# Normalized input projections feeding mLSTM and sparse attention branches, merged and projected

A Trainium2 kernel in Tile, and a series of changes to it. Each change is traced through the code, then its result is given.

The kernel normalizes four 128-token blocks of x, transposes them on the PE, and keeps the result as a high and a low float32r part, `hTh` and `hTl`, so that each product is built from three float32r passes. In the opening phase `stats` computes a block's scaling factor, `normed` applies it on the vector engine, `turned` transposes into PSUM, `high` and `low` write the two parts, and `some_of` accumulates the small projections in one bank per block. Later phases run Winograd-style matrix products, compressed and block attention, an mLSTM branch, and the final merge, projection and norm. ACT and DVE instructions up to `P6` of the first winograd call, and the PE's in the opening phase, are held to program order, while semaphores derived from the tiles' reads and writes order the engines against each other. PSUM banks come from four tags: three `pp`, two `ps`, two `pt` and one `po`.

## The kernel

This version passes the check below. Parts that the changes do not touch are left out, as marked.

~~~python
from collections import deque
import numpy as np
import concourse.bacc as _bacc
import concourse.bass as bass
import concourse.tile as tile
from concourse import mybir
from concourse._compat import with_exitstack
from concourse.bass_utils import run_bass_kernel_spmd
F32 = mybir.dt.float32
F32R = mybir.dt.float32r
I32 = mybir.dt.int32
AF = mybir.ActivationFunctionType
OP = mybir.AluOpType
AX = mybir.AxisListType.X
T = 512
D = 1024
NT = T // 128
ND = D // 128
EPS = 1e-6
BIG = 1e30
NEGINF = -3.0e38
FILL = 3
START_FILL = 12
LAG = 3
NORM_FILL = 30
MQ, MK, MV, MO, MZ, MI = 0, 1024, 2048, 3072, 4096, 5120
NQ, NKC, NVC, NKS, NVS, NKW, NVW = 5128, 5640, 5768, 5896, 6024, 6152, 6280
NG, NZ, GA, GB = 6408, 6432, 6944, 7968
NCMP = 31
CI, CTRI, CROT, CCAUS, CDM, CCM, CC01, CINV, CEND = np.cumsum(
    [0, 128, 128, 128, 512, 128, 128, 128, 8]
).tolist()
def _constants():
    c = np.zeros((128, CEND), np.float32)
    p = np.arange(128)
    c[:, CI : CI + 128] = np.eye(128)
    c[:, CTRI : CTRI + 128] = p[:, None] <= p[None, :]
    for base in (0, 64):
        for i in range(8):
# ... lines 40 to 52 left out
def build(
    ctx, tc, x, positions, norm_g, w_in, conv_q_w, conv_q_b, conv_k_w, conv_k_b, b_igate,
    b_fgate, mh_norm_g, cmp_pos_k, cmp_w1_k, cmp_w2_k, cmp_pos_v, cmp_w1_v, cmp_w2_v,
    b_nsa_gate, w_branch_a, w_branch_b, w_out, final_norm_g, consts, out,
):
    nc = tc.nc
    ordered = {"act", "dve"}
    class Engine:
        def __init__(self, eng, name):
            self.eng, self.name = eng, name
        def __getattr__(self, op):
            fn = getattr(self.eng, op)
            def call(*args, **kw):
                ins = fn(*args, **kw)
                if self.name in ordered:
                    tc.keep_in_program_order(ins)
                return ins
            return call
    keep = tc.keep_in_program_order
    pe, pool = Engine(nc.tensor, "pe"), nc.gpsimd
    act, dve = Engine(nc.scalar, "act"), Engine(nc.vector, "dve")
    A = act.activation
    pers = ctx.enter_context(tc.tile_pool(name="pers", bufs=1))
    wp = ctx.enter_context(tc.tile_pool(name="wp", bufs=2))
    dram = ctx.enter_context(tc.tile_pool(name="dram", bufs=1, space=bass.MemoryType.DRAM))
    psum = ctx.enter_context(tc.tile_pool(name="psum", bufs=2, space=bass.MemoryType.PSUM))
    def bank(tag, bufs):
        return psum.tile([128, 512], F32, name=tag, tag=tag, bufs=bufs)
    PP = lambda: bank("pp", 3)
    PS = lambda: bank("ps", 2)
    PT = lambda: bank("pt", 2)
    PO = lambda: bank("po", 1)
    def f(ap):
        return ap.bitcast(F32)
    cpos = pers.tile([128, 32], F32, name="cpos")
    li = pers.tile([128, NT, 4], F32, name="li")
    lf = pers.tile([128, NT, 4], F32, name="lf")
    Fc = pers.tile([128, NT, 4], F32, name="Fc")
    rotR = pers.tile([128, 128], F32R, name="rotR")
    cst = pers.tile([128, CEND], F32, name="cst")
    ident = cst[:, CI : CI + 128]
    mhalf = pers.tile([128, 4], F32, name="mhalf")
    pool.memset(mhalf, -0.5)
    def rsqrt(pl, v, n, tag):
        r = pl.tile([128, n], F32, name=tag + "r", tag=tag + "r")
        t = pl.tile([128, n], F32, name=tag + "t", tag=tag + "t")
        pool.tensor_tensor(r, v, mhalf[:, :n], OP.pow)
        dve.tensor_tensor(t, v, r, OP.mult)
        dve.tensor_tensor(t, t, r, OP.mult)
        dve.tensor_scalar(t, t, -0.5, 1.5, OP.mult, OP.add)
        dve.tensor_tensor(r, r, t, OP.mult)
        return r
    def split(src, hi, lo, eng="a"):
        if eng == "a":
            A(hi, src, AF.Copy)
        elif eng == "p":
            pool.tensor_scalar(hi, src, 1.0, 1.0, OP.mult, OP.mult)
        else:
            dve.tensor_copy(hi, src)
        dve.tensor_tensor(lo, src, f(hi), OP.subtract)
    wv = w_in[0].rearrange("(k p) c -> p k c", p=128)
    def weights(src, eng="a"):
        nk, n = src.shape[1], src.shape[2]
        raw = wp.tile([128, nk, n], F32, name="wr", tag="wr", bufs=3)
        nc.sync.dma_start(raw, src)
        hi = wp.tile([128, nk, n], F32R, name="wh", tag="wh", bufs=4)
        lo = wp.tile([128, nk, n], F32R, name="wl", tag="wl", bufs=4)
        split(raw, hi, lo, eng)
        return hi, lo
    def wcols(c0):
        return weights(wv[:, :, c0 : c0 + 128])
    def wwide(view, c0):
        ws = [weights(view[:, k : k + 4, c0 : c0 + 256]) for k in (0, 4)]
        return (lambda k: ws[k // 4][0][:, k % 4, :]), (lambda k: ws[k // 4][1][:, k % 4, :])
    def mm3(ps, lh, ll, rh, rl, ks, start=True, stop=True):
        n = len(ks)
        for i, k in enumerate(ks):
            a, b, c, d = lh(k), ll(k), rh(k), rl(k)
            pe.matmul(ps, a, c, start=start and i == 0, stop=False)
            pe.matmul(ps, a, d, start=False, stop=False)
            pe.matmul(ps, b, c, start=False, stop=stop and i == n - 1)
    class Stream:
        def __init__(self, ahead):
            self.ahead, self.jobs, self.ready, self.cur = ahead, deque(), deque(), None
        def add(self, load, gen):
            self.jobs.append((load, gen))
        def fetch(self):
            while self.jobs and len(self.ready) < self.ahead:
                load, gen = self.jobs.popleft()
                self.ready.append((load(), gen))
# ... lines 143 to 154 left out
        def run(self, jobs=1):
            for _ in range(jobs):
                self.step(1)
                while self.cur is not None:
                    self.step(1)
        def drain(self):
            while self.cur is not None or self.jobs or self.ready:
                self.step(1)
    def passes(ps, lh, ll, rh, rl, nk):
        for k in range(nk):
            a, b, c, d = lh(k), ll(k), rh(k), rl(k)
            pe.matmul(ps, a, c, start=k == 0, stop=False)
            yield
            pe.matmul(ps, a, d, start=False, stop=False)
            yield
            pe.matmul(ps, b, c, start=False, stop=k == nk - 1)
            if k < nk - 1:
                yield
# ... lines 173 to 188 left out
    def gate_ab(base, j):
        def post(ps):
            s = np0.tile([128, T], F32, name="sg", tag="sg", bufs=2)
            A(s, ps, AF.Tanh, scale=0.5)
            nc.sync.dma_start(gD[base, j], s)
        cols(base + j * 128, post)
    prm = pers.tile([128, 8, 11], F32, name="prm")
    gates = pers.tile([128, NT, 24], F32, name="gates")
    sel = pers.tile([128, 4], F32R, name="sel")
    cs = pers.tile([128, NT, 4], F32, name="cs")
    em = pers.tile([128, NT, 4], F32, name="em")
    lfs = pers.tile([128, NT, 4], F32, name="lfs")
    hTh = pers.tile([128, ND, T], F32R, name="hTh", tag="hTh")
    hTl = pers.tile([128, ND, T], F32R, name="hTl", tag="hTl")
    ghl = pers.tile([128, T], F32R, name="ghl")
    gate = pers.tile([128, NT, D], F32, name="gate", tag="gate")
    vD = dram.tile([128, NT, D], F32, name="vD")
    gD = {
        (b, j): dram.tile([128, T], F32, name=f"gD{b}_{j}") for b in (GA, GB) for j in range(ND)
    }
    nsa0 = tc.tile_pool(name="nsa0", bufs=1)
    np0 = nsa0.__enter__()
    vsw = np0.tile([128, NT, 2, 2, 2, 64], F32R, name="vsw")
    Ct = np0.tile([128, T], F32, name="Ct")
    St = np0.tile([128, T], F32, name="St")
    gp = np0.tile([128, NT, 32], F32, name="gp")
    tiny = np0.tile([128, 640], F32, name="tiny")
    posT = tiny[:, 256:260]
    wrp = tc.tile_pool(name="wrp", bufs=1, reuse_waits="tile")
    wr_ = wrp.__enter__()
    pairs = {(0, 0): "R0", (1, 0): "R1", (0, 1): "R2", (1, 1): "R3"}
    def quarter(view, i, j):
        qs = [wr_.tile([128, 2, 512], F32, name="R", tag=pairs[i, j], bufs=2) for _ in range(2)]
        for n, q in enumerate(qs):
            ks = slice(i * 4 + n * 2, i * 4 + n * 2 + 2)
            nc.sync.dma_start(q, view[:, ks, j * 512 : j * 512 + 512])
        return qs
    def next_matrix():
        pairs[0, 0], pairs[1, 0] = pairs[1, 0], pairs[0, 0]
    def quarters(view, order=((0, 0), (1, 0), (0, 1), (1, 1))):
        return {ij: quarter(view, *ij) for ij in order}
    vview = wv[:, :, MV : MV + D]
    def hilo(qs):
        out = []
        for q in qs:
            hi = wp.tile([128, 2, 512], F32R, name="wh", tag="wh", bufs=4)
            lo = wp.tile([128, 2, 512], F32R, name="wl", tag="wl", bufs=4)
            split(q, hi, lo)
            out.append((hi, lo))
        return out
    with tc.tile_pool(name="ph0", bufs=2, side="right") as p0, tc.tile_pool(
        name="small", bufs=1, side="right"
    ) as sp:
        SW = 288
        xts = [p0.tile([128, D], F32, name="xt", tag="xt", bufs=4) for _ in range(NT)]
        raw = sp.tile([128, ND, SW], F32, name="sraw")
        grow = p0.tile([128, D], F32, name="grow", bufs=1)
        keep(nc.scalar.dma_start(grow[96:97, :], norm_g))
        act.preload_act_table_set("natural_log_exp_and_others")
        ordered.add("pe")
        zero = p0.tile([128, 384], F32R, name="zero", bufs=1)
        dve.memset(f(zero), 0.0)
        dve.memset(grow[:96, :], 0.0)
        idle = PO()
        def warm(n):
            for _ in range(n):
                pe.matmul(idle[:, :256], zero[:, :128], zero[:, 128:], start=True, stop=True)
        warm(9)
        for hs in (slice(0, 512), slice(512, D)):
            nc.sync.dma_start(xts[0][:, hs], x[0, 0:128, hs])
        nc.sync.dma_start(cst[:, :CTRI], consts[:, :CTRI])
        nc.sync.dma_start(xts[1], x[0, 128:256, :])
        for k in (0, 4):
            ks = slice(k, k + 4)
            nc.sync.dma_start(raw[:, ks, 0:128], wv[:, ks, NVS : NVS + 128])
            nc.sync.dma_start(raw[:, ks, 128:280], wv[:, ks, NVW : NVW + 152])
            nc.sync.dma_start(raw[:, ks, 280:288], wv[:, ks, MI : MI + 8])
        for tb in range(2, NT):
            nc.sync.dma_start(xts[tb], x[0, tb * 128 : (tb + 1) * 128, :])
        one = p0.tile([128, 128], F32, name="one", bufs=1)
        pool.memset(one, 1.0)
        gB = []
        for hf in range(2):
            ps = PS()
            pe.matmul(ps, one[:97], grow[:97, hf * 512 : hf * 512 + 512], start=True, stop=True)
            gB.append(ps)
        warm(6)
        shi = sp.tile([128, ND, SW], F32R, name="shi")
        slo = sp.tile([128, ND, SW], F32R, name="slo")
        def small_hi(k, eng):
            ks = slice(k, k + 2)
            if eng == "a":
                A(shi[:, ks], raw[:, ks], AF.Copy)
            else:
                keep(pool.tensor_scalar(shi[:, ks], raw[:, ks], 1.0, 1.0, OP.mult, OP.mult))
        def small_lo(k):
            ks = slice(k, k + 2)
            dve.tensor_tensor(slo[:, ks], raw[:, ks], f(shi[:, ks]), OP.subtract)
        ssq = p0.tile([128, NT + 1], F32, name="ssq", bufs=1)
        rs = []
        def squares(tb):
            sq = p0.tile([128, D], F32, name="sq", tag="sq", bufs=1)
            for n in range(1 if tb else 2):
                hs = slice(0, D) if tb else slice(n * 512, n * 512 + 512)
                part = ssq[:, NT * n + tb : NT * n + tb + 1]
                A(sq[:, hs], xts[tb][:, hs], AF.Square, accum_out=part, scale=D**-0.5)
        def factor(tb):
            v = p0.tile([128, 1], F32, name="v", tag="v", bufs=4)
            r = p0.tile([128, 1], F32, name="r", tag="r", bufs=4)
            rs.append(r)
            keep(pool.tensor_scalar(v, ssq[:, tb : tb + 1], EPS, None, OP.add))
            if tb == 0:
                keep(pool.tensor_tensor(v, v, ssq[:, NT : NT + 1], OP.add))
            keep(pool.tensor_tensor(r, v, mhalf[:, 0:1], OP.pow))
        def stats(tb):
            squares(tb)
            factor(tb)
        bif = sp.tile([128, 8], F32, name="bif")
        bng = sp.tile([128, 24], F32, name="bng")
        for j in (0, 1):
            for base in (GA, GB):
                gate_ab(base, j)
        def evacuate(tb, ps):
            pv = ps[:, 0:256].rearrange("p (b g d) -> p b g d", b=2, g=2)
            for b in range(2):
                split(pv[:, b], vsw[:, tb, b, :, 0, :], vsw[:, tb, b, :, 1, :])
            dve.tensor_tensor(gp[:, tb, 0:24], ps[:, 256:280], bng, OP.add)
            dve.tensor_tensor(gp[:, tb, 24:32], ps[:, 280:288], bif, OP.add)
        stats(0)
        blk = [slice(tb * 128, tb * 128 + 128) for tb in range(NT)]
        banks = {}
        def normed(tb, hf):
            hs = slice(hf * 512, hf * 512 + 512)
            xv = xts[tb][:, hs]
            dve.scalar_tensor_tensor(xv, xv, rs[tb][:, 0:1], gB[hf], OP.mult, OP.mult)
        def turned(tb, hf, bank):
            for k in range(4):
                o = hf * 512 + k * 128
                pe.transpose(bank[:, k * 128 : (k + 1) * 128], xts[tb][:, o : o + 128], ident)
            banks[tb, hf] = bank.rearrange("p (k t) -> p k t", k=4)
        def high(tb, hf):
            A(hTh[:, hf * 4 : hf * 4 + 4, blk[tb]], banks[tb, hf], AF.Copy)
        def whole(tb, hf):
            q = gate[:, tb // 2 * 2 + hf].rearrange("p (k t) -> p k t", k=4)
            A(q[:, :, tb % 2 * 128 : tb % 2 * 128 + 128], banks[tb, hf], AF.Copy)
        def low(tb, hf):
            ks = slice(hf * 4, hf * 4 + 4)
            dve.tensor_tensor(
                hTl[:, ks, blk[tb]], banks[tb, hf], f(hTh[:, ks, blk[tb]]), OP.subtract
            )
        sums = {}
        def some_of(tb, kind, ks, stop=False):
            ks = list(ks)
            start = tb not in sums
            if start:
                sums[tb] = PP()
            for k in ks:
                l = (hTl if kind == "lh" else hTh)[:, k, blk[tb]]
                r = (slo if kind == "hl" else shi)[:, k, :]
                pe.matmul(
                    sums[tb][:, :SW], l, r, start=start and k == ks[0], stop=stop and k == ks[-1]
                )
        lo4, hi4 = range(4), range(4, 8)
        normed(0, 0)
        turned(0, 0, PT())
        warm(3)
        normed(0, 1)
        turned(0, 1, PT())
        stats(1)
        small_hi(0, "p")
        high(0, 0)
        high(0, 1)
        small_hi(2, "a")
        warm(4)
        low(0, 0)
        normed(1, 0)
        turned(1, 0, PP())
        some_of(0, "hh", lo4)
        normed(1, 1)
        turned(1, 1, idle)
        low(0, 1)
        small_hi(6, "p")
        high(1, 0)
        high(1, 1)
        small_hi(4, "a")
        small_lo(0)
        small_lo(2)
        low(1, 0)
        low(1, 1)
        some_of(0, "lh", lo4)
        some_of(1, "hh", lo4)
        some_of(0, "hh", hi4)
        some_of(0, "lh", hi4)
        some_of(1, "hh", hi4)
        some_of(0, "hl", lo4)
        some_of(1, "hl", lo4)
        some_of(1, "lh", lo4)
        some_of(1, "lh", hi4)
        whole(0, 0)
        whole(0, 1)
        stats(2)
        small_lo(6)
        small_lo(4)
        some_of(0, "hl", (6, 7, 4, 5), stop=True)
        some_of(1, "hl", (6, 7, 4, 5), stop=True)
        whole(1, 0)
        whole(1, 1)
        stats(3)
        nc.sync.dma_start(bif[:, 0:4], b_igate[0].partition_broadcast(128))
        nc.sync.dma_start(bif[:, 4:8], b_fgate[0].partition_broadcast(128))
        nc.sync.dma_start(bng, b_nsa_gate[0].partition_broadcast(128))
        for hf in range(2):
            normed(2, hf)
            turned(2, hf, PT())
        three = idle, PS()
        for hf in range(2):
            normed(3, hf)
            turned(3, hf, three[hf])
        vq = quarters(vview, ((0, 0), (1, 0)))
        for tb in (2, 3):
            for hf in range(2):
                high(tb, hf)
                low(tb, hf)
            if tb == 2:
                evacuate(0, sums[0])
        w1 = hilo(vq[0, 0])
        evacuate(1, sums[1])
        for tb in (3, 2):
            for hf in (1, 0):
                whole(tb, hf)
        for tb in (2, 3):
            some_of(tb, "hh", lo4)
            some_of(tb, "hl", lo4)
            some_of(tb, "hh", hi4)
            some_of(tb, "hl", hi4)
            some_of(tb, "lh", lo4)
            some_of(tb, "lh", hi4, stop=True)
        ordered.discard("pe")
        evacuate(2, sums[2])
        stream.fetch()
        vq.update(quarters(vview, ((0, 1), (1, 1))))
        evacuate(NT - 1, sums[3])
        sp.tile([128, 120], F32, name="pad")
    wino = tc.tile_pool(name="wino", bufs=1, reuse_waits="tile")
    wn = wino.__enter__()
    parts = {
        k: (wn.tile([128, 4, 256], F32R, name=k + "h"), wn.tile([128, 4, 256], F32R, name=k + "l"))
# ... lines 436 to 440 left out
    def token_sums():
# ... lines 442 to 448 left out
        yield
        split(c, *parts["S2"])
        split(a, *parts["S3"])
        yield
        split(b, *parts["S1"])
        split(d, *parts["S4"])
    def plus(dst, a, b, held=lambda ins: ins):
        for d, x, y in zip(dst, a, b):
            held(dve.tensor_tensor(d, x, y, OP.add))
        return dst
    def product(banks, k, ws, start=True, tbs=(0, 1), cs=slice(0, 512)):
        ah, al = parts[k]
        for tb in tbs:
            ts = slice(tb * 128, tb * 128 + 128)
            for c in range(4):
                wh, wl = (w[:, c % 2, cs] for w in ws[c // 2])
                first, last = start and c == 0, c == 3
                m = lambda l, r, first=False, last=False: pe.matmul(
                    banks[tb][:, cs], l, r, start=first, stop=last, skip_group_check=True
                )
                m(ah[:, c, ts], wh, first)
                m(ah[:, c, ts], wl)
                m(al[:, c, ts], wh, False, last)
    WS = lambda: [wn.tile([128, 2, 512], F32, name="T", tag="T", bufs=4) for _ in range(2)]
    def winograd(qs, target, sink, between=(), w1=None):
        between = dict(between)
        def keep(banks, tag):
            out = []
            for tb, b in enumerate(banks):
                t = wn.tile([128, 512], F32, name=tag, tag=f"{tag}{tb}")
                A(t, b, AF.Copy)
                out.append(t)
            return out
        def finish(j, half, banks, kept, op):
            for i in range(2):
                tb = half * 2 + i
                t = target(j, tb)
                dve.tensor_tensor(t, banks[i], kept[i], op)
                sink(j, tb, t)
        def do(name):
            for fn in between.get(name, ()):
                fn()
        b11, b21, b12, b22 = qs[0, 0], qs[1, 0], qs[0, 1], qs[1, 1]
        X = [PS() for _ in range(2)]
        product(X, "A11", w1 or hilo(b11))
        do("P1")
        a = keep(X, "ka")
        Z = [PP() for _ in range(2)]
        w2 = hilo(b21)
# ... lines 498 to 508 left out
        do("P6")
        z = keep(X, "kz")
        w7 = hilo(t3)
        t4 = plus(t2, t2, b21)
        product(X, "S3", w7, False)
        do("P7")
        w = keep(X, "kw")
        w4 = hilo(t4)
        t1 = plus(WS(), b11, b12)
# ... lines 518 to 521 left out
        Y = [PT() for _ in range(2)]
# ... lines 523 to 527 left out
    def staged(j, tb):
        return wn.tile([128, 512], F32, name="cq", tag="cq", bufs=2)
    def part(j, tb):
        return gate[:, tb, j * 512 : j * 512 + 512]
    def v_out(j, tb, t):
        if t.space == bass.MemoryType.PSUM:
            c = staged(j, tb)
            A(c, t, AF.Copy)
            t = c
        nc.sync.dma_start(vD[:, tb, j * 512 : j * 512 + 512], t)
    def o_out(j, tb, t):
        A(part(j, tb), t, AF.Tanh, scale=0.5)
    zt = []
    def z_out(j, tb, t):
        if not zt:
            zt.append(wn.tile([128, D], F32, name="zt", tag="zt"))
        u = zt[0][:, tb % 2 * 512 : tb % 2 * 512 + 512]
        A(u, t, AF.Tanh, scale=0.5)
        dve.scalar_tensor_tensor(u, u, 1.0, t, OP.add, OP.mult)
        g = part(j, tb)
        dve.scalar_tensor_tensor(g, g, 1.0, u, OP.add, OP.mult)
    def params():
        nc.sync.dma_start(cst[:, CTRI:], consts[:, CTRI:])
        rows = wn.tile([128, D], F32, name="zt", tag="zt")[:11]
        crow = tiny[:32, 384:512]
        pi = tiny[:4, 512:640].bitcast(I32)
        nc.sync.dma_start(pi, positions[0].rearrange("(a b) -> a b", a=4))
        nc.sync.dma_start(crow[0:16, :], cmp_pos_k[0].rearrange("(a b) d -> a (b d)", b=2))
        nc.sync.dma_start(crow[16:32, :], cmp_pos_v[0].rearrange("(a b) d -> a (b d)", b=2))
        r0 = 0
        for a in (conv_q_w, conv_q_b, conv_k_w, conv_k_b, mh_norm_g):
            src = a[0] if len(a.shape) == 3 else a
            nc.sync.dma_start(rows[r0 : r0 + src.shape[0], :], src)
            r0 += src.shape[0]
        yield
        pool.tensor_scalar(rotR, cst[:, CROT : CROT + 128], 1.0, 1.0, OP.mult, OP.mult)
        ps = PP()
        for k in range(8):
# ... lines 566 to 574 left out
    def angles():
        ang = tiny[:, 0:64].rearrange("p (i b j) -> p i b j", i=2, b=NT)
        kk = tiny[:, 64:128].rearrange("p (i b j) -> p i b j", i=2, b=NT)
        sc = tiny[:, 128:192].rearrange("p (i b j) -> p i b j", i=2, b=NT)
        inv = cst[:, CINV : CINV + 8]
        for i in range(2):
            dve.tensor_tensor(
# ... lines 582 to 585 left out
        MAGIC = 12582912.0
# ... lines 587 to 596 left out
        pads = wn.tile([128, D], F32, name="zt", tag="zt")
# ... lines 598 to 602 left out
        for g in range(2):
            for o in (0, 8):
                dve.tensor_copy(cpad[:, :, g, o : o + 8], sc[:, 1])
                dve.tensor_copy(spad[:, :, g, o : o + 8], sc[:, 0])
        A(gates, gp[:, :, 0:24], AF.Tanh, scale=0.5)
        dve.tensor_scalar(gates, gates, 0.5, 0.5, OP.mult, OP.add)
        dve.tensor_copy(li, gp[:, :, 24:28])
        fa = tiny[:, 260:276].rearrange("p (b h) -> p b h", b=NT)
        fe = tiny[:, 276:292].rearrange("p (b h) -> p b h", b=NT)
        fz = tiny[:, 292:308].rearrange("p (b h) -> p b h", b=NT)
        fq = tiny[:, 308:324].rearrange("p (b h) -> p b h", b=NT)
        A(fa, gp[:, :, 28:32], AF.Abs)
        A(fe, fa, AF.Exp, scale=-1.0)
        dve.tensor_scalar(fz, fe, 2.0, None, OP.add)
# ... lines 617 to 623 left out
        dve.tensor_tensor(fz, fa, fz, OP.mult)
        dve.scalar_tensor_tensor(lf, gp[:, :, 28:32], 0.0, fz, OP.min, OP.subtract)
        yield
        for src, dst in ((cpad, Ct), (spad, St)):
# ... lines 628 to 632 left out
            A(dst, ps, AF.Copy)
    sums = token_sums()
    step = lambda: next(sums, None)
    job = stream.run
    more = params()
    load = lambda: next(more)
    turn = angles()
    winograd(vq, staged, v_out, {
        "P1": (step,), "t3": (job,), "t2": (job, load), "P2": (step,), "w6": (job, step, job),
        "P6": (ordered.clear,), "P7": (lambda: next(more, None),), "P4": (lambda: next(turn),), "P5": (lambda: next(turn, None),),
    }, w1)
    next_matrix()
    winograd(quarters(wv[:, :, MO : MO + D]), part, o_out)
    for base in (GA, GB):
        gate_ab(base, 2)
    next_matrix()
    winograd(quarters(wv[:, :, MZ : MZ + D]), staged, z_out, {"P6": (job,), "P4": (job,)})
    wino.__exit__(None, None, None)
    wrp.__exit__(None, None, None)
# ... lines 652 to 655 left out
    nsa = tc.tile_pool(name="nsa", bufs=1)
    np_ = nsa.__enter__()
    KC = [np_.tile([128, 2, 2, 32], F32R, name=f"KC{g}") for g in range(2)]
    VC = [np_.tile([128, 2, 2, 64], F32R, name=f"VC{g}") for g in range(2)]
    rp = tc.tile_pool(name="rope", bufs=2)
    rpp = rp.__enter__()
    yb_pool = tc.tile_pool(name="ybp", bufs=1, side="right")
    ybp = yb_pool.__enter__()
    ybh = ybp.tile([128, 4, T], F32R, name="ybh")
    ybl = ybp.tile([128, 4 * T + 264], F32R, name="ybl")[:, : 4 * T]
# ... lines 666 to 668 left out
    def silu2(dst, ps, pl, tag, bufs=2):
        t = pl.tile([128, T], F32, name="sl", tag=tag, bufs=bufs)
        A(t, ps, AF.Tanh, scale=0.5)
        dve.scalar_tensor_tensor(dst, t, 1.0, ps, OP.add, OP.mult)
    def rope_a(ps):
        h = rpp.tile([128, T], F32R, name="rh", tag="rh")
        l = rpp.tile([128, T], F32R, name="rl", tag="rl")
        split(ps, h, l)
        a = rpp.tile([128, T], F32, name="ra", tag="ra")
        dve.tensor_tensor(a, ps, Ct, OP.mult)
        return h, l, a
    def rope_b(h, l, a):
        pr = PP()
        pe.matmul(pr, rotR, h, start=True, stop=False)
        pe.matmul(pr, rotR, l, start=False, stop=True)
        b = rpp.tile([128, T], F32, name="rb", tag="rb", bufs=1)
        dve.tensor_tensor(b, pr, St, OP.mult)
        dve.tensor_tensor(a, a, b, OP.add)
        return a
    cmp_pool = tc.tile_pool(name="cmp", bufs=1, side="right")
    cp = cmp_pool.__enter__()
    Xs, W1, W2, roped = [], [], [], {}
    for i, (w1, w2) in enumerate(((cmp_w1_k, cmp_w2_k), (cmp_w1_v, cmp_w2_v))):
        W1.append(cp.tile([128, 16, 128], F32, name=f"w1t{i}"))
        W2.append(cp.tile([128, 2, 64], F32, name=f"w2t{i}"))
    def blocks(i):
        def post(ps):
            w1, w2 = ((cmp_w1_k, cmp_w2_k), (cmp_w1_v, cmp_w2_v))[i]
            nc.sync.dma_start(W1[i], w1[0].rearrange("(j q) h -> q j h", q=128))
            for g in range(2):
                nc.sync.dma_start(W2[i][:, g, :], w2[0])
            Z = cp.tile([128, 2, 256], F32, name=f"Z{i}")
            for g in range(2):
# ... lines 702 to 708 left out
            X = cp.tile([128, 16, 2, 32], F32, name=f"X{i}")
# ... lines 710 to 719 left out
    def hidden(i):
        ph = PS()
        for j in range(16):
            pe.matmul(
# ... lines 724 to 726 left out
        u = cp.tile([128, 64], F32, name=f"u{i}")
        u2 = cp.tile([128, 64], F32, name=f"u2{i}")
# ... lines 729 to 736 left out
    def compress_k(hd):
        pk = PS()
        pe.matmul(pk[:, 0:64], W2[0].rearrange("p g d -> p (g d)"), hd, start=True, stop=True)
        for g in range(2):
            for hh in range(2):
                s = slice(hh * 64, hh * 64 + 64)
                split(pk[s, g * 32 : g * 32 + 32], KC[g][s, 0, hh, :], KC[g][s, 1, hh, :])
    def compress_v(hd):
        pk = PS()
        pe.matmul(pk[:64, 0:64], hd, W2[1][:, 0, :], start=True, stop=True)
        for g in range(2):
            for hh in range(2):
                s = slice(hh * 32, hh * 32 + 32)
                split(pk[g * 32 : g * 32 + 32, 0:64], VC[g][s, hh, 0, :], VC[g][s, hh, 1, :])
            dve.tensor_copy(VC[g][64:128], f(VC[g][0:64]))
    KK = [[np_.tile([128, 2, T], F32R, name=f"k{g}{i}") for i in range(2)] for g in range(2)]
    def keys(b, k):
        for g in range(2):
            s = slice(g * 64, g * 64 + 64)
            o = slice((1 - g) * 64, (1 - g) * 64 + 64)
            kh, kl = KK[g][0][:, b], KK[g][1][:, b]
            A(kh[s, :], k[s, :], AF.Copy)
            dve.tensor_tensor(kl[s, :], k[s, :], f(kh[s, :]), OP.subtract)
            nc.sync.dma_start(f(kh[o, :]), f(kh[s, :]))
            nc.sync.dma_start(f(kl[o, :]), f(kl[s, :]))
    heads = {}
    def queries(c):
        def post(ps):
            roped["q", c] = rope_a(ps)
        cols(NQ + c * 128, post)
    def query_heads(c):
# ... lines 768 to 770 left out
        for hh in range(2):
            s = slice(hh * 64, hh * 64 + 64)
            o = slice((1 - hh) * 64, (1 - hh) * 64 + 64)
            t = rpp.tile([128, T], F32R, name="Th", tag=f"Th{hh}")
# ... lines 775 to 778 left out
    def kpost(b):
        def post(ps):
            roped["k", b] = rope_a(ps)
        return post
    outs = {}
    def zpath(c):
        def post(ps):
            oc = outs.pop(c)
            nz = rpp.tile([128, T], F32, name="nz", tag="z", bufs=1)
            silu2(nz, ps, rpp, "slt", 1)
            dve.scalar_tensor_tensor(oc, oc, 0.5, nz, OP.mult, OP.mult)
            split(oc, ybh[:, c, :], ybl[:, c, :])
        cols(NZ + c * 128, post)
    queries(0)
    later = [(base, j) for j in range(3, ND) for base in (GA, GB)]
    def some(n):
        for base, j in later[:n]:
            gate_ab(base, j)
        del later[:n]
# ... lines 798 to 804 left out
    def mgate():
        pool.memset(f(ghl), 0.0)
        pool.memset(f(sel), 0.0)
        for o in (0, 32):
            keep(dve.tensor_copy(sel[o : o + 4, :], ident[0:4, 0:4]))
        ones = np_.tile([128, 128], F32, name="ones")
        pool.memset(ones, 1.0)
# ... lines 812 to 816 left out
        fl = lambda t: t.rearrange("p b h -> p (b h)")
        pe.matmul(pg[:, 0:16], cst[:, CTRI : CTRI + 128], fl(lf), start=True, stop=False)
        pe.matmul(pg[:, 0:16], ones, fl(lfs), start=False, stop=True)
        dve.tensor_copy(Fc, pg[:, 0:16].rearrange("p (b h) -> p b h", b=NT))
        dve.tensor_tensor(cs, li, Fc, OP.subtract)
# ... lines 822 to 825 left out
        gx = rpp.tile([4, T], F32, name="gx", tag="rb", bufs=1)
        cT = rpp.tile([4, T], F32, name="cT", tag="z", bufs=1)
        dve.tensor_copy(cT, pc[:4, :])
        dve.tensor_tensor_scan(gx, cT, cT, 0.0, OP.max, OP.max)
        split(gx, ghl[0:4, :], ghl[32:36, :], "d")
        for _ in range(4):
            yield
# ... lines 833 to 852 left out
    ap_ = tc.tile_pool(name="att", bufs=2)
    at = ap_.__enter__()
    causal = cst[:, CCAUS : CCAUS + 512]
    POFF = [0, 128, 384, 768]
    KOFF = [0, 512, 896, 1152]
    gv = gates.rearrange("p b (h r) -> p b h r", r=3)
    cm = cst[:, CCM : CCM + 128].rearrange("p (b n) -> p b n", b=NT)
    c01 = cst[:, CC01 : CC01 + 128].rearrange("p (b n) -> p b n", b=NT)
    comp = {}
    def compressed(c):
        g = c // 2
        H, L, _ = heads[c]
        psc = PP()
        kcv = KC[g].rearrange("p i g n -> p (i g n)")
        for qb in range(NT):
            qs, o = slice(qb * 128, qb * 128 + 128), qb * 128
            pe.matmul(psc[:, o : o + 128], H[:, qs], kcv, start=True, stop=False)
            pe.matmul(psc[:, o : o + 64], L[:, qs], kcv[:, 0:64], start=False, stop=True)
        sc = at.tile([128, NT, 2, 32], F32, name="sc", tag="sc", bufs=1)
        mx = at.tile([128, 8, 8], F32, name="mx", tag="mx")[:, 0, :]
# ... lines 873 to 896 left out
        pc = at.tile([128, T], F32R, name="pc", tag="pc", bufs=1)
# ... lines 898 to 900 left out
    def softmax_block(c, hh, b, qb, pss, P, st):
        n = (qb + 1) * 128
        pv = P[:, POFF[qb] : POFF[qb] + n]
        dve.tensor_tensor_reduce(
            out=pv, in0=pss, in1=causal[:, 512 - n : 512], scale=-0.125,
            scalar=-NEGINF, op0=OP.add, op1=OP.min, accum_out=st[:, 0, qb : qb + 1],
        )
        A(pv, pv, AF.Exp, bias=st[:, 0, qb : qb + 1], scale=-1.0, accum_out=st[:, 1, qb : qb + 1])
# ... lines 909 to 931 left out
    def ptrans(P, kb):
# ... lines 933 to 939 left out
        th = at.tile([128, 512], F32R, name="pth", tag="pth", bufs=3)
        tl = at.tile([128, 512], F32R, name="ptl", tag="ptl", bufs=3)
        split(pt[:, :n], th[:, :n], tl[:, :n])
        return th, tl
    def pvmul(c, b, kb, po, th, tl):
        n = 512 - kb * 128
        vl = vsw[:, kb, b, c // 2].rearrange("p h d -> p (h d)")
        pe.matmul(po[:, kb * 128 :], vl, th[:, :n], start=False, stop=False)
        pe.matmul(po[:, kb * 128 :], vl, tl[:, :n], start=False, stop=b == 1 and kb == 3)
    def collect(c, hh, po):
        s = slice(hh * 64, hh * 64 + 64)
        if hh == 0:
            outs[c] = at.tile([128, T], F32, name="oc", tag="oc")
        oc = outs[c]
        A(oc[s, :], po[64:128, :], AF.Copy)
        dve.tensor_tensor(oc[s, :], po[0:64, :], oc[s, :], OP.add)
        if hh == 1:
            zpath(c)
            stream.jobs.rotate(1)
    units = [(c, hh, b) for c in range(4) for hh in range(2) for b in range(2)]
    side = []
    def tick(n=FILL):
        stream.step(n)
        for gen in list(side):
            if next(gen, side) is side:
                side.remove(gen)
    def new_p():
        return (
            at.tile([128, 1280], F32, name="P", tag="P", bufs=3),
            at.tile([128, 8, NT], F32, name="st", tag="st", bufs=4),
        )
# ... lines 971 to 997 left out
            def apply(c=c, hh=hh, b=b, kb=kb, tt=tt):
                if b == 0 and kb == 0:
                    acc[0] = PO()
                    vc = VC[c // 2][:, hh].rearrange("p i d -> p (i d)")
                    pe.matmul(acc[0], vc, comp[c], start=True, stop=False)
                pvmul(c, b, kb, acc[0], *tt)
                if b == 1 and kb == 3:
                    collect(c, hh, acc[0])
# ... lines 1006 to 1018 left out
    yap = ctx.enter_context(tc.tile_pool(name="yap", bufs=1))
    yah = yap.tile([128, ND, T], F32R, name="yah", tag="yah")
    yal = yap.tile([128, ND, T], F32R, name="yal", tag="yal")
    sgp = ctx.enter_context(tc.tile_pool(name="sgp", bufs=3))
    mlp = tc.tile_pool(name="ml", bufs=1)
# ... lines 1024 to 1026 left out
    def conv(i, h, e):
        def post(ps):
            if e == 0:
                qk[i, h] = (
                    mp.tile([128, 2, T], F32R, name=f"qkh{i}", tag=f"qkh{i}"),
                    mp.tile([128, 2, T], F32R, name=f"qkl{i}", tag=f"qkl{i}"),
# ... lines 1033 to 1036 left out
            u = mp.tile([128, T], F32, name="u", tag="u", bufs=2)
# ... lines 1038 to 1040 left out
            th = mp.tile([128, T], F32, name="th", tag="th", bufs=1)
# ... lines 1042 to 1046 left out
    def values(h):
        v = wp.tile([128, NT, 256], F32, name="wr", tag="wr", bufs=3)
        nc.sync.dma_start(v, vD[:, :, h * 256 : h * 256 + 256])
        vh = mp.tile([128, NT * 258 + 120], F32R, name="vh", tag="vh")[:, : NT * 258]
        vh = vh.rearrange("p (b d) -> p b d", b=NT)
        vl = mp.tile([128, NT, 256], F32R, name="vl", tag="vl")
        vv[h] = vh, vl
        pool.memset(f(vh[:, :, 256:257]), 1.0)
        pool.memset(f(vh[:, :, 257:258]), 0.0)
        split(v, vh[:, :, 0:256], vl)
# ... lines 1057 to 1060 left out
    def branch(base, j, yh, yl, nk):
        def gen(w):
# ... lines 1063 to 1069 left out
            if base == GB:
                if not merged:
                    merged.append(pers.tile([128, ND, T], F32, name="mB", tag="hTh"))
# ... lines 1073 to 1076 left out
        def load():
            halves[base, j] = sgp.tile([128, T], F32, name="s", tag="s")
            nc.sync.dma_start(halves[base, j], gD[base, j])
            if nk == ND:
                return weights(wav[:, :, j * 128 : j * 128 + 128])
            if j % 2 == 0:
                halves["w"] = weights(wbv[:, :, j * 128 : j * 128 + 256])
            return halves["w"]
# ... lines 1085 to 1093 left out
    for h in range(4):
# ... lines 1095 to 1099 left out
        dg = mp.tile([128, T], F32, name="dg", tag="dg")
# ... lines 1101 to 1104 left out
        Dm = mp.tile([128, 1280], F32, name="Dm", tag="Dm")
# ... lines 1106 to 1111 left out
        Sh = mp.tile([128, 1280], F32R, name="Sh", tag="Sh")
        Sl = mp.tile([128, 1280], F32R, name="Sl", tag="Sl")
# ... lines 1114 to 1125 left out
        num = mp.tile([128, NT, 258], F32, name="num", tag="num")
        bs = mp.tile([128, NT, 6], F32, name="bs", tag="bs")
        mv = mp.tile([128, NT, 2], F32, name="mv", tag="mv")
# ... lines 1129 to 1144 left out
        rho = mp.tile([128, NT], F32, name="rho", tag="rho")
        va = mp.tile([128, NT], F32, name="va", tag="va")
# ... lines 1147 to 1180 left out
    with tc.tile_pool(name="fin", bufs=1, reuse_waits="tile") as fp:
        meh = fp.tile([128, ND, T], F32R, name="meh")
        mel = fp.tile([128, ND, T], F32R, name="mel")
        Sh_ = pers.tile([128, 4, 4, 256], F32R, name="mSh", tag="hTl")
        Sl_ = pers.tile([128, 4, 4, 256], F32R, name="mSl", tag="gate")
# ... lines 1186 to 1190 left out
        def merged_sums(i):
            a, b = merged[0][:, i], merged[0][:, i + 4]
            a1, a2, b1, b2 = a[:, :256], a[:, 256:], b[:, :256], b[:, 256:]
            dve.tensor_tensor(b2, a2, b2, OP.subtract)
            dve.tensor_tensor(a2, a1, a2, OP.subtract)
            dve.tensor_tensor(a1, b2, a1, OP.subtract)
            dve.tensor_tensor(b1, a1, b1, OP.add)
            sums_split(i, a, 0)
        def sums_split(i, t, c):
            split(
                t, Sh_[:, i, c : c + 2, :].rearrange("p s t -> p (s t)"),
                Sl_[:, i, c : c + 2, :].rearrange("p s t -> p (s t)"),
            )
        waiting = deque()
        def settle():
            j = waiting.popleft()
            m = merged[0][:, j]
            split(m, meh[:, j], mel[:, j])
            return j
        def merge(j, s):
            m = merged[0][:, j]
            keep(dve.tensor_tensor(m, s, m, OP.add))
            waiting.append(j)
            if len(waiting) > 1:
                k = settle()
                if k in (4, 5, 6):
                    merged_sums(k - 4)
# ... lines 1218 to 1220 left out
        def tiles(tag, bufs):
            return [fp.tile([128, 2, 512], F32, name=tag, tag=tag, bufs=bufs) for _ in range(2)]
        def load(i, j, ts):
            for n, t in enumerate(ts):
                ks = slice(i * 4 + n * 2, i * 4 + n * 2 + 2)
                nc.sync.dma_start(t, wov[:, ks, j * 512 : j * 512 + 512])
            return ts
        def added(ts, more):
            for t, m in zip(ts, more):
                pool.dma_start(t, m, accum_op=OP.add)
            return ts
# ... lines 1232 to 1251 left out
        xo = yap.tile([128, NT, D], F32, name="xo", tag="yah")
        for tb in range(NT):
            nc.sync.dma_start(xo[:, tb], x[0, tb * 128 : tb * 128 + 128, :])
        late = yap.tile([128, 8, 512], F32, name="late", tag="yal")
        fg = late[:, 6:8].rearrange("p a c -> p (a c)")
        nc.sync.dma_start(fg, final_norm_g.partition_broadcast(128))
        junk = pers.tile([128, ND, T], F32, name="junk", tag="hTh")
        fs = fp.tile([128, NT, 4], F32, name="fs")
        fb = fp.tile([128, NT], F32, name="fb")
        fr = fp.tile([128, NT], F32, name="fr")
        def aside(banks, n, j, half, scale):
            for i, bank in enumerate(banks):
                t, tb = late[:, n * 2 + i], half * 2 + i
                A(t, bank, AF.Copy, scale=scale)
                pool.dma_start(xo[:, tb, j * 512 : j * 512 + 512], t, accum_op=OP.add)
        def join(tb, cs, bank, scale=0.5):
            xv = xo[:, tb, cs]
            dve.scalar_tensor_tensor(xv, bank, scale, xv, OP.mult, OP.add)
        def square(tb, cs, n):
            j = junk[:, tb * 2 + n % 2, : cs.stop - cs.start]
            A(j, xo[:, tb, cs], AF.Square, accum_out=fs[:, tb, n : n + 1], scale=D**-0.5)
        def times(tb, cs):
            dve.tensor_tensor(xo[:, tb, cs], xo[:, tb, cs], fg[:, cs], OP.mult)
        def begin(tb):
            keep(pool.tensor_scalar(fb[:, tb : tb + 1], fs[:, tb, 0:1], EPS, None, OP.add))
        def more(tb, n):
            v = fb[:, tb : tb + 1]
            keep(pool.tensor_tensor(v, v, fs[:, tb, n : n + 1], OP.add))
        def factor(tb, n):
            more(tb, n)
            keep(pool.tensor_tensor(fr[:, tb : tb + 1], fb[:, tb : tb + 1], mhalf[:, 0:1], OP.pow))
        def store(tb, cs, queue=nc.sync):
            queue.dma_start(out[0, tb * 128 : tb * 128 + 128, cs], xo[:, tb, cs])
        def scaled(tb, cs, queue=nc.sync):
            A(xo[:, tb, cs], xo[:, tb, cs], AF.Copy, scale=fr[:, tb : tb + 1])
            store(tb, cs, queue)
        def both(tb, cs):
            xv = xo[:, tb, cs]
            dve.scalar_tensor_tensor(xv, xv, fr[:, tb : tb + 1], fg[:, cs], OP.mult, OP.mult)
        L, R = slice(0, 512), slice(512, 1024)
        def left(tb, bank):
            join(tb, L, bank)
            square(tb, L, 0)
            times(tb, L)
            begin(tb)
        X = [PS() for _ in range(2)]
        product(X, "M11", w1)
        aside(X, 0, 0, 0, 0.5)
        Z = [PP() for _ in range(2)]
# ... lines 1301 to 1306 left out
        V = [PT() for _ in range(2)]
# ... lines 1308 to 1321 left out
        Y = [PP() for _ in range(3)]
# ... lines 1323 to 1331 left out
        w3 = [
            tuple(wp.tile([128, 2, 512], F32R, name=t, tag=t, bufs=4) for t in ("wh", "wl"))
# ... lines 1334 to 1381 left out
_INS = (
# ... lines 1383 to 1386 left out
def kernel(**inputs):
# ... lines 1388 to 1390 left out
    aps = {
        k: nc.dram_tensor(k, a.shape, mybir.dt.from_np(a.dtype), kind="ExternalInput").ap()
        for k, a in arrays.items()
    }
    out = nc.dram_tensor("out", (1, T, D), F32, kind="ExternalOutput").ap()
# ... lines 1396 to 1400 left out
~~~

## The check

Each version is built for the chip and then run in the instruction-level simulator with its race detector on. The run must end, and the outputs must be finite and agree with the reference within bounds. A version can fail by a data race (a PSUM bank conflict among them), a semaphore race, a deadlock, NaN or inf, wrong values, a read of memory that it has not written, or a refusal by the build. The simulator fills memory that was never written with NaN and refuses most reads of bytes that still belong to an earlier tile. Tile gives a tile its slot at its first write; tiles of one tag take their slots in the order in which the code first writes them, while other ready work may be reordered; a deadlock over slots is found when the kernel is built.

## Change 1, to the kernel above

~~~diff
--- before.py
+++ after.py
@@ -256,7 +256,6 @@
         warm(9)
         for hs in (slice(0, 512), slice(512, D)):
             nc.sync.dma_start(xts[0][:, hs], x[0, 0:128, hs])
-        nc.sync.dma_start(cst[:, :CTRI], consts[:, :CTRI])
         nc.sync.dma_start(xts[1], x[0, 128:256, :])
         for k in (0, 4):
             ks = slice(k, k + 4)
@@ -349,6 +348,7 @@
                     sums[tb][:, :SW], l, r, start=start and k == ks[0], stop=stop and k == ks[-1]
                 )
         lo4, hi4 = range(4), range(4, 8)
+        stats(1)
         normed(0, 0)
         turned(0, 0, PT())
         warm(3)
~~~

The change removes the load of cst[:, :CTRI] from the sync queue and adds a stats(1) call before normed(0, 0), beside the existing one. Two things are to be checked: whether rs[tb] is the factor of block tb in every normed call, and whether ident is written before turned passes it to pe.transpose.

`rs` is filled by `rs.append(r)` in call order, and the calls become stats(0), stats(1), stats(1), stats(2), stats(3). Its positions 0 to 4 hold the factors of blocks 0, 1, 1, 2 and 3, so normed(2, hf) and normed(3, hf) would scale with the factors of blocks 1 and 2. That is a fault, but one of finite numbers, and its first effect comes at normed(2, 0).

`ident` is `cst[:, CI : CI + 128]`. The offsets start at CI = 0 and CTRI = 128, so it is exactly the column range that the deleted DMA filled. The other load of the tile, `cst[:, CTRI:]` in params, starts at column 128 and is issued only inside the first winograd, after the whole opening phase.

turned(0, 0, PT()) is the second call after the added stats(1). It hands `ident` to `pe.transpose` while nothing has written these columns, so the dependency tracking has no write to wait for. The PE reads unwritten bytes of `cst` at block 0, long before block 2's wrong factor is used.

Verdict: it reads memory that it has not written, or goes out of bounds.

Result: the version read memory that it had not written, or went out of bounds.

~~~text
RuntimeError: Attempt to read data for sbuf tensor cst_71 (id: 11) accessed memory that's uninitialized
~~~

## Change 2, to the kernel above

~~~diff
--- before.py
+++ after.py
@@ -245,6 +245,7 @@
         grow = p0.tile([128, D], F32, name="grow", bufs=1)
         keep(nc.scalar.dma_start(grow[96:97, :], norm_g))
         act.preload_act_table_set("natural_log_exp_and_others")
+        keep(nc.scalar.dma_start(cst[:, :CTRI], consts[:, :CTRI]))
         ordered.add("pe")
         zero = p0.tile([128, 384], F32R, name="zero", bufs=1)
         dve.memset(f(zero), 0.0)
@@ -256,7 +257,6 @@
         warm(9)
         for hs in (slice(0, 512), slice(512, D)):
             nc.sync.dma_start(xts[0][:, hs], x[0, 0:128, hs])
-        nc.sync.dma_start(cst[:, :CTRI], consts[:, :CTRI])
         nc.sync.dma_start(xts[1], x[0, 128:256, :])
         for k in (0, 4):
             ks = slice(k, k + 4)
@@ -303,17 +303,14 @@
         def stats(tb):
             squares(tb)
             factor(tb)
-        bif = sp.tile([128, 8], F32, name="bif")
-        bng = sp.tile([128, 24], F32, name="bng")
+        bias = sp.tile([128, 32], F32, name="bias")
         for j in (0, 1):
             for base in (GA, GB):
                 gate_ab(base, j)
         def evacuate(tb, ps):
             pv = ps[:, 0:256].rearrange("p (b g d) -> p b g d", b=2, g=2)
-            for b in range(2):
-                split(pv[:, b], vsw[:, tb, b, :, 0, :], vsw[:, tb, b, :, 1, :])
-            dve.tensor_tensor(gp[:, tb, 0:24], ps[:, 256:280], bng, OP.add)
-            dve.tensor_tensor(gp[:, tb, 24:32], ps[:, 280:288], bif, OP.add)
+            split(pv, vsw[:, tb, :, :, 0, :], vsw[:, tb, :, :, 1, :])
+            dve.tensor_tensor(gp[:, tb], ps[:, 256:288], bias, OP.add)
         stats(0)
         blk = [slice(tb * 128, tb * 128 + 128) for tb in range(NT)]
         banks = {}
@@ -349,6 +346,7 @@
                     sums[tb][:, :SW], l, r, start=start and k == ks[0], stop=stop and k == ks[-1]
                 )
         lo4, hi4 = range(4), range(4, 8)
+        stats(1)
         normed(0, 0)
         turned(0, 0, PT())
         warm(3)
@@ -375,51 +373,58 @@
         small_lo(2)
         low(1, 0)
         low(1, 1)
+        some_of(0, "hh", hi4)
         some_of(0, "lh", lo4)
         some_of(1, "hh", lo4)
-        some_of(0, "hh", hi4)
+        some_of(1, "hh", hi4)
         some_of(0, "lh", hi4)
-        some_of(1, "hh", hi4)
         some_of(0, "hl", lo4)
         some_of(1, "hl", lo4)
         some_of(1, "lh", lo4)
         some_of(1, "lh", hi4)
+        stats(2)
         whole(0, 0)
         whole(0, 1)
-        stats(2)
-        small_lo(6)
-        small_lo(4)
-        some_of(0, "hl", (6, 7, 4, 5), stop=True)
-        some_of(1, "hl", (6, 7, 4, 5), stop=True)
+        stats(3)
         whole(1, 0)
         whole(1, 1)
-        stats(3)
-        nc.sync.dma_start(bif[:, 0:4], b_igate[0].partition_broadcast(128))
-        nc.sync.dma_start(bif[:, 4:8], b_fgate[0].partition_broadcast(128))
-        nc.sync.dma_start(bng, b_nsa_gate[0].partition_broadcast(128))
+        for o, b in ((0, b_nsa_gate), (24, b_igate), (28, b_fgate)):
+            nc.sync.dma_start(bias[:, o : o + b.shape[1]], b[0].partition_broadcast(128))
+        vq = quarters(vview, ((0, 0), (1, 0)))
+        normed(2, 0)
+        turned(2, 0, PT())
+        high(2, 0)
+        small_lo(4)
+        some_of(0, "hl", (4, 5))
+        some_of(1, "hl", (4, 5))
+        small_lo(6)
+        some_of(0, "hl", (6, 7), stop=True)
+        some_of(1, "hl", (6, 7), stop=True)
+        normed(2, 1)
+        turned(2, 1, PT())
+        high(2, 1)
+        some_of(2, "hh", lo4)
+        normed(3, 0)
+        turned(3, 0, idle)
+        some_of(2, "hh", hi4)
+        normed(3, 1)
+        turned(3, 1, PS())
+        low(2, 0)
+        low(2, 1)
+        evacuate(0, sums[0])
         for hf in range(2):
-            normed(2, hf)
-            turned(2, hf, PT())
-        three = idle, PS()
-        for hf in range(2):
-            normed(3, hf)
-            turned(3, hf, three[hf])
-        vq = quarters(vview, ((0, 0), (1, 0)))
-        for tb in (2, 3):
-            for hf in range(2):
-                high(tb, hf)
-                low(tb, hf)
-            if tb == 2:
-                evacuate(0, sums[0])
+            high(3, hf)
+            low(3, hf)
         w1 = hilo(vq[0, 0])
         evacuate(1, sums[1])
         for tb in (3, 2):
             for hf in (1, 0):
                 whole(tb, hf)
         for tb in (2, 3):
-            some_of(tb, "hh", lo4)
+            if tb == 3:
+                some_of(tb, "hh", lo4)
+                some_of(tb, "hh", hi4)
             some_of(tb, "hl", lo4)
-            some_of(tb, "hh", hi4)
             some_of(tb, "hl", hi4)
             some_of(tb, "lh", lo4)
             some_of(tb, "lh", hi4, stop=True)
~~~

The change moves the cst[:, :CTRI] load to the scalar queue, merges bif and bng into bias, adds an early stats(1), and interleaves blocks 2 and 3 with the remaining sums. Two things are to be checked: whether hTh[:, :, blk[2]] is written before some_of(2, "hh", ...) reads it, and whether rs[tb] holds block tb's factor in every normed call.

high(2, 0) follows turned(2, 0, PT()) and writes `hTh[:, 0:4, blk[2]]`; high(2, 1) follows turned(2, 1, PT()) and writes planes 4 to 7. Both stand above some_of(2, "hh", lo4) and some_of(2, "hh", hi4), so the PE waits on ACT's copies and this place holds. `shi[:, 4:6]` is covered too, since small_hi(4, "a") remains ahead of some_of(0, "hh", hi4).

`factor` appends one tile to `rs` at each call, and `normed` indexes the list by `tb`. The diff puts a stats(1) before normed(0, 0), and the unchanged lines after turned(0, 1, PT()) still contain the old one. The sequence is stats(0), stats(1), stats(1), stats(2), stats(3), which leaves `rs[2]` with block 1's factor and `rs[3]` with block 2's. Block 3's own factor lands in `rs[4]`, which no `normed` call reaches.

normed(2, hf) and normed(3, hf) then multiply their rows by a neighbour's factor. Every read is of written memory and every wait is met, so finite but wrongly scaled activations for tokens 256 to 511 flow into the later products.

Verdict: it gives wrong values.

Result: the version gave wrong values.

~~~text
output 0 (1, 512, 1024): relative error 8.216e-02 (under 2e-2 is asked for); farthest at (0, 395, 457): -1.6756607294082642 for -0.5363112688064575
~~~

## Change 3, to the kernel above

~~~diff
--- before.py
+++ after.py
@@ -245,6 +245,7 @@
         grow = p0.tile([128, D], F32, name="grow", bufs=1)
         keep(nc.scalar.dma_start(grow[96:97, :], norm_g))
         act.preload_act_table_set("natural_log_exp_and_others")
+        keep(nc.scalar.dma_start(cst[:, :CTRI], consts[:, :CTRI]))
         ordered.add("pe")
         zero = p0.tile([128, 384], F32R, name="zero", bufs=1)
         dve.memset(f(zero), 0.0)
@@ -256,7 +257,6 @@
         warm(9)
         for hs in (slice(0, 512), slice(512, D)):
             nc.sync.dma_start(xts[0][:, hs], x[0, 0:128, hs])
-        nc.sync.dma_start(cst[:, :CTRI], consts[:, :CTRI])
         nc.sync.dma_start(xts[1], x[0, 128:256, :])
         for k in (0, 4):
             ks = slice(k, k + 4)
@@ -303,17 +303,14 @@
         def stats(tb):
             squares(tb)
             factor(tb)
-        bif = sp.tile([128, 8], F32, name="bif")
-        bng = sp.tile([128, 24], F32, name="bng")
+        bias = sp.tile([128, 32], F32, name="bias")
         for j in (0, 1):
             for base in (GA, GB):
                 gate_ab(base, j)
         def evacuate(tb, ps):
             pv = ps[:, 0:256].rearrange("p (b g d) -> p b g d", b=2, g=2)
-            for b in range(2):
-                split(pv[:, b], vsw[:, tb, b, :, 0, :], vsw[:, tb, b, :, 1, :])
-            dve.tensor_tensor(gp[:, tb, 0:24], ps[:, 256:280], bng, OP.add)
-            dve.tensor_tensor(gp[:, tb, 24:32], ps[:, 280:288], bif, OP.add)
+            split(pv, vsw[:, tb, :, :, 0, :], vsw[:, tb, :, :, 1, :])
+            dve.tensor_tensor(gp[:, tb], ps[:, 256:288], bias, OP.add)
         stats(0)
         blk = [slice(tb * 128, tb * 128 + 128) for tb in range(NT)]
         banks = {}
@@ -349,61 +346,65 @@
                     sums[tb][:, :SW], l, r, start=start and k == ks[0], stop=stop and k == ks[-1]
                 )
         lo4, hi4 = range(4), range(4, 8)
+        stats(1)
         normed(0, 0)
         turned(0, 0, PT())
         warm(3)
         normed(0, 1)
         turned(0, 1, PT())
-        stats(1)
         small_hi(0, "p")
+        small_hi(2, "a")
         high(0, 0)
-        high(0, 1)
-        small_hi(2, "a")
-        warm(4)
-        low(0, 0)
         normed(1, 0)
         turned(1, 0, PP())
+        high(0, 1)
+        normed(1, 1)
         some_of(0, "hh", lo4)
-        normed(1, 1)
         turned(1, 1, idle)
-        low(0, 1)
+        small_hi(4, "a")
         small_hi(6, "p")
         high(1, 0)
         high(1, 1)
-        small_hi(4, "a")
+        low(0, 0)
         small_lo(0)
+        low(0, 1)
         small_lo(2)
         low(1, 0)
         low(1, 1)
+        some_of(0, "hh", hi4)
         some_of(0, "lh", lo4)
         some_of(1, "hh", lo4)
-        some_of(0, "hh", hi4)
+        some_of(1, "hh", hi4)
         some_of(0, "lh", hi4)
-        some_of(1, "hh", hi4)
         some_of(0, "hl", lo4)
         some_of(1, "hl", lo4)
         some_of(1, "lh", lo4)
         some_of(1, "lh", hi4)
+        stats(2)
         whole(0, 0)
         whole(0, 1)
-        stats(2)
-        small_lo(6)
-        small_lo(4)
-        some_of(0, "hl", (6, 7, 4, 5), stop=True)
-        some_of(1, "hl", (6, 7, 4, 5), stop=True)
+        stats(3)
         whole(1, 0)
         whole(1, 1)
-        stats(3)
-        nc.sync.dma_start(bif[:, 0:4], b_igate[0].partition_broadcast(128))
-        nc.sync.dma_start(bif[:, 4:8], b_fgate[0].partition_broadcast(128))
-        nc.sync.dma_start(bng, b_nsa_gate[0].partition_broadcast(128))
-        for hf in range(2):
-            normed(2, hf)
-            turned(2, hf, PT())
+        for o, b in ((0, b_nsa_gate), (24, b_igate), (28, b_fgate)):
+            nc.sync.dma_start(bias[:, o : o + b.shape[1]], b[0].partition_broadcast(128))
+        normed(2, 0)
+        turned(2, 0, PT())
+        small_lo(4)
+        some_of(0, "hl", (4, 5))
+        some_of(1, "hl", (4, 5))
+        small_lo(6)
+        some_of(0, "hl", (6, 7), stop=True)
+        some_of(1, "hl", (6, 7), stop=True)
+        normed(2, 1)
+        turned(2, 1, PT())
+        some_of(2, "hh", lo4)
         three = idle, PS()
-        for hf in range(2):
-            normed(3, hf)
-            turned(3, hf, three[hf])
+        normed(3, 0)
+        turned(3, 0, three[0])
+        some_of(2, "hh", hi4)
+        normed(3, 1)
+        turned(3, 1, three[1])
         vq = quarters(vview, ((0, 0), (1, 0)))
         for tb in (2, 3):
             for hf in range(2):
@@ -417,9 +418,10 @@
             for hf in (1, 0):
                 whole(tb, hf)
         for tb in (2, 3):
-            some_of(tb, "hh", lo4)
+            if tb == 3:
+                some_of(tb, "hh", lo4)
+                some_of(tb, "hh", hi4)
             some_of(tb, "hl", lo4)
-            some_of(tb, "hh", hi4)
             some_of(tb, "hl", hi4)
             some_of(tb, "lh", lo4)
             some_of(tb, "lh", hi4, stop=True)
~~~

The change moves the cst[:, :CTRI] load to the scalar queue, merges the biases, moves stats(1) earlier, and reorders the copies, transposes and partial sums of all four blocks. Two things are to be checked: whether gB[0] has had its last read before turned(3, 1, three[1]) first writes its bank, and whether high(2, hf) writes hTh before some_of(2, "hh", ...) reads it.

`gB[0]` and `gB[1]` occupy the two `ps` buffers. `three = idle, PS()` names a third tile, but its slot is taken only at the first write, in turned(3, 1, three[1]). `gB[0]` is read by normed(tb, 0), the last time in normed(3, 0), which is printed above that write. normed(3, 1), which the transpose needs anyway, follows it on the ordered vector engine. The bank is free by then, so this place holds.

`some_of(2, "hh", lo4)` passes `hTh[:, k, blk[2]]` for k = 0 to 3 as the stationary operand, that is, columns 256 to 383. By that line the high calls issued are those of blocks 0 and 1, which fill columns 0 to 255. high(2, hf) stands in the loop below `vq = quarters(vview, ((0, 0), (1, 0)))`, after some_of(2, "hh", lo4) and some_of(2, "hh", hi4).

Dependencies follow the order of the code, so the matmul has no write to wait for, and the later ACT copy is instead held behind the matmul as a write after a read. The PE therefore loads unwritten columns of `hTh`.

Verdict: it reads memory that it has not written, or goes out of bounds.

Result: the version read memory that it had not written, or went out of bounds.

~~~text
RuntimeError: Attempt to read data for sbuf tensor hTh_80 (id: 19) accessed memory that's uninitialized
~~~

## Change 4, to the kernel above

~~~diff
--- before.py
+++ after.py
@@ -245,6 +245,7 @@
         grow = p0.tile([128, D], F32, name="grow", bufs=1)
         keep(nc.scalar.dma_start(grow[96:97, :], norm_g))
         act.preload_act_table_set("natural_log_exp_and_others")
+        keep(nc.scalar.dma_start(cst[:, :CTRI], consts[:, :CTRI]))
         ordered.add("pe")
         zero = p0.tile([128, 384], F32R, name="zero", bufs=1)
         dve.memset(f(zero), 0.0)
@@ -256,7 +257,6 @@
         warm(9)
         for hs in (slice(0, 512), slice(512, D)):
             nc.sync.dma_start(xts[0][:, hs], x[0, 0:128, hs])
-        nc.sync.dma_start(cst[:, :CTRI], consts[:, :CTRI])
         nc.sync.dma_start(xts[1], x[0, 128:256, :])
         for k in (0, 4):
             ks = slice(k, k + 4)
@@ -303,17 +303,14 @@
         def stats(tb):
             squares(tb)
             factor(tb)
-        bif = sp.tile([128, 8], F32, name="bif")
-        bng = sp.tile([128, 24], F32, name="bng")
+        bias = sp.tile([128, 32], F32, name="bias")
         for j in (0, 1):
             for base in (GA, GB):
                 gate_ab(base, j)
         def evacuate(tb, ps):
             pv = ps[:, 0:256].rearrange("p (b g d) -> p b g d", b=2, g=2)
-            for b in range(2):
-                split(pv[:, b], vsw[:, tb, b, :, 0, :], vsw[:, tb, b, :, 1, :])
-            dve.tensor_tensor(gp[:, tb, 0:24], ps[:, 256:280], bng, OP.add)
-            dve.tensor_tensor(gp[:, tb, 24:32], ps[:, 280:288], bif, OP.add)
+            split(pv, vsw[:, tb, :, :, 0, :], vsw[:, tb, :, :, 1, :])
+            dve.tensor_tensor(gp[:, tb], ps[:, 256:288], bias, OP.add)
         stats(0)
         blk = [slice(tb * 128, tb * 128 + 128) for tb in range(NT)]
         banks = {}
@@ -349,77 +346,83 @@
                     sums[tb][:, :SW], l, r, start=start and k == ks[0], stop=stop and k == ks[-1]
                 )
         lo4, hi4 = range(4), range(4, 8)
+        stats(1)
         normed(0, 0)
         turned(0, 0, PT())
         warm(3)
         normed(0, 1)
         turned(0, 1, PT())
-        stats(1)
         small_hi(0, "p")
+        small_hi(2, "a")
         high(0, 0)
-        high(0, 1)
-        small_hi(2, "a")
-        warm(4)
-        low(0, 0)
         normed(1, 0)
         turned(1, 0, PP())
+        high(0, 1)
+        normed(1, 1)
         some_of(0, "hh", lo4)
-        normed(1, 1)
         turned(1, 1, idle)
-        low(0, 1)
+        small_hi(4, "a")
         small_hi(6, "p")
         high(1, 0)
         high(1, 1)
-        small_hi(4, "a")
+        low(0, 0)
         small_lo(0)
+        low(0, 1)
         small_lo(2)
         low(1, 0)
         low(1, 1)
+        some_of(0, "hh", hi4)
         some_of(0, "lh", lo4)
         some_of(1, "hh", lo4)
-        some_of(0, "hh", hi4)
+        some_of(1, "hh", hi4)
         some_of(0, "lh", hi4)
-        some_of(1, "hh", hi4)
         some_of(0, "hl", lo4)
         some_of(1, "hl", lo4)
         some_of(1, "lh", lo4)
         some_of(1, "lh", hi4)
+        stats(2)
         whole(0, 0)
         whole(0, 1)
-        stats(2)
-        small_lo(6)
-        small_lo(4)
-        some_of(0, "hl", (6, 7, 4, 5), stop=True)
-        some_of(1, "hl", (6, 7, 4, 5), stop=True)
+        stats(3)
         whole(1, 0)
         whole(1, 1)
-        stats(3)
-        nc.sync.dma_start(bif[:, 0:4], b_igate[0].partition_broadcast(128))
-        nc.sync.dma_start(bif[:, 4:8], b_fgate[0].partition_broadcast(128))
-        nc.sync.dma_start(bng, b_nsa_gate[0].partition_broadcast(128))
+        for o, b in ((0, b_nsa_gate), (24, b_igate), (28, b_fgate)):
+            nc.sync.dma_start(bias[:, o : o + b.shape[1]], b[0].partition_broadcast(128))
+        vq = quarters(vview, ((0, 0), (1, 0)))
+        normed(2, 0)
+        turned(2, 0, PT())
+        high(2, 0)
+        small_lo(4)
+        some_of(0, "hl", (4, 5))
+        some_of(1, "hl", (4, 5))
+        small_lo(6)
+        some_of(0, "hl", (6, 7), stop=True)
+        some_of(1, "hl", (6, 7), stop=True)
+        normed(2, 1)
+        turned(2, 1, PT())
+        high(2, 1)
+        some_of(2, "hh", lo4)
+        normed(3, 0)
+        turned(3, 0, idle)
+        some_of(2, "hh", hi4)
+        normed(3, 1)
+        turned(3, 1, PS())
+        low(2, 0)
+        low(2, 1)
+        evacuate(0, sums[0])
         for hf in range(2):
-            normed(2, hf)
-            turned(2, hf, PT())
-        three = idle, PS()
-        for hf in range(2):
-            normed(3, hf)
-            turned(3, hf, three[hf])
-        vq = quarters(vview, ((0, 0), (1, 0)))
-        for tb in (2, 3):
-            for hf in range(2):
-                high(tb, hf)
-                low(tb, hf)
-            if tb == 2:
-                evacuate(0, sums[0])
+            high(3, hf)
+            low(3, hf)
         w1 = hilo(vq[0, 0])
         evacuate(1, sums[1])
         for tb in (3, 2):
             for hf in (1, 0):
                 whole(tb, hf)
         for tb in (2, 3):
-            some_of(tb, "hh", lo4)
+            if tb == 3:
+                some_of(tb, "hh", lo4)
+                some_of(tb, "hh", hi4)
             some_of(tb, "hl", lo4)
-            some_of(tb, "hh", hi4)
             some_of(tb, "hl", hi4)
             some_of(tb, "lh", lo4)
             some_of(tb, "lh", hi4, stop=True)
~~~

The change moves the cst[:, :CTRI] load to the scalar queue, merges the biases into bias, moves stats(1) and the first quarters call earlier, and interleaves the blocks' transposes, copies and sums. Two things are to be checked: whether high(2, hf) fills hTh before some_of(2, "hh", ...) reads it, and whether every reused PP, PT and PS bank is released by work ordered before its next first write.

high(2, 0) writes `hTh[:, 0:4, blk[2]]` and high(2, 1) writes planes 4 to 7. Both are printed above some_of(2, "hh", lo4), so the matmuls wait on the two ACT copies. `shi` is complete as well: small_hi runs for 0, 2, 4 and 6 before some_of(0, "hh", hi4). stats runs once per block in ascending order, so `rs[tb]` matches `tb`. The three bias loads stand above evacuate(0, sums[0]) and start at columns 0, 24 and 28 of `bias`, where the former `bng` and the two halves of `bif` were added, and turned still waits for the moved load of `ident`.

The three `pp` banks go to turned(1, 0, PP()), `sums[0]` and `sums[1]`. `sums[2]` is the fourth and reuses the first, whose readers high(1, 0), low(1, 0) and whole(1, 0) all precede it; `sums[3]` follows evacuate(0, sums[0]). The `pt` banks of block 0 are last read by whole(0, 0) and whole(0, 1), above turned(2, 0, PT()). The third `ps` tile is written in turned(3, 1, PS()), after normed(3, 0) and normed(3, 1), the last reads of `gB`. `idle` is rewritten for block 3 after whole(1, 1).

Each of these waits points to an earlier line, so the ordered engines cannot close a circle.

Verdict: it passes the check.

Result: the version passed the check.

## Change 5, on top of change 4

~~~diff
--- before.py
+++ after.py
@@ -352,16 +352,19 @@
         warm(3)
         normed(0, 1)
         turned(0, 1, PT())
+        stats(1)
         small_hi(0, "p")
+        high(0, 0)
+        high(0, 1)
         small_hi(2, "a")
-        high(0, 0)
+        warm(4)
+        low(0, 0)
         normed(1, 0)
         turned(1, 0, PP())
-        high(0, 1)
+        some_of(0, "hh", lo4)
         normed(1, 1)
-        some_of(0, "hh", lo4)
         turned(1, 1, idle)
-        small_hi(4, "a")
+        low(0, 1)
         small_hi(6, "p")
         high(1, 0)
         high(1, 1)
@@ -388,10 +391,8 @@
         whole(1, 1)
         for o, b in ((0, b_nsa_gate), (24, b_igate), (28, b_fgate)):
             nc.sync.dma_start(bias[:, o : o + b.shape[1]], b[0].partition_broadcast(128))
-        vq = quarters(vview, ((0, 0), (1, 0)))
         normed(2, 0)
         turned(2, 0, PT())
-        high(2, 0)
         small_lo(4)
         some_of(0, "hl", (4, 5))
         some_of(1, "hl", (4, 5))
@@ -400,19 +401,20 @@
         some_of(1, "hl", (6, 7), stop=True)
         normed(2, 1)
         turned(2, 1, PT())
-        high(2, 1)
         some_of(2, "hh", lo4)
+        three = idle, PS()
         normed(3, 0)
-        turned(3, 0, idle)
+        turned(3, 0, three[0])
         some_of(2, "hh", hi4)
         normed(3, 1)
-        turned(3, 1, PS())
-        low(2, 0)
-        low(2, 1)
-        evacuate(0, sums[0])
-        for hf in range(2):
-            high(3, hf)
-            low(3, hf)
+        turned(3, 1, three[1])
+        vq = quarters(vview, ((0, 0), (1, 0)))
+        for tb in (2, 3):
+            for hf in range(2):
+                high(tb, hf)
+                low(tb, hf)
+            if tb == 2:
+                evacuate(0, sums[0])
         w1 = hilo(vq[0, 0])
         evacuate(1, sums[1])
         for tb in (3, 2):
~~~

The change restores much of the original opening order around stats(1), high and low, and returns the quarters call and the high calls of block 2 to after turned(3, 1, three[1]). Two things are to be checked: whether shi[:, 4:6] is written before its readers run, and whether hTh[:, :, blk[2]] is written before some_of(2, "hh", ...) reads it.

The version it starts from calls small_hi with 0, 2, 4 and 6. This diff deletes the line `small_hi(4, "a")` after turned(1, 1, idle) and adds no other call with 4. The remaining calls fill planes 0 to 3 and 6 to 7 of `shi`. After low(1, 1) the first PE work is some_of(0, "hh", hi4), whose first matmul takes `shi[:, 4, :]`; small_lo(4) reads the same planes on the vector engine. Neither has a writer to wait for.

high(2, 0) and high(2, 1) move into the loop below turned(3, 1, three[1]), while some_of(2, "hh", lo4) stays above it. `hTh[:, :, blk[2]]` is thus also read before it is written. The PE is in program order here, and some_of(0, "hh", hi4) precedes that call, so `shi` is met first.

A third fault is the second stats(1), which leaves `rs[2]` and `rs[3]` with the factors of blocks 1 and 2; it only yields finite wrong numbers. The run stops at the read of planes 4 and 5 of `shi`, which nothing filled.

Verdict: it reads memory that it has not written, or goes out of bounds.

Result: the version read memory that it had not written, or went out of bounds.

~~~text
RuntimeError: Attempt to read data for sbuf tensor shi_163 (id: 36) accessed memory that's uninitialized
~~~
